# A change to a kernel

A Trainium2 kernel in raw Bass. Each change is traced through the code before it is run; then its result is given, and at the end why.

## The inputs

From the reference program:

~~~python
D_MODEL = 1024
BATCH = 1
SEQ = 256
DEPTH = 2
ATTN_HEADS = 8
HEAD_DIM = 64
ATTN_WIDTH = ATTN_HEADS * HEAD_DIM
CONV_GROUPS = 8
CONV_WIDTH = D_MODEL - ATTN_WIDTH
CONV_KERNEL = 31
MIX_IN = 3 * ATTN_WIDTH + 2 * CONV_WIDTH
ROPE_THETA = 10000.0
MOBA_BLOCK = 256
MOBA_TOPK = 3
MOBA_Q_CHUNK = 32
PEER_HEADS = 8
PEER_NKEYS = 128
PEER_EXPERTS = PEER_NKEYS * PEER_NKEYS
PEER_QDIM = 256
PEER_HALF = PEER_QDIM // 2
PEER_TOPK = 16
PEER_TOK_CHUNK = 128
DEEPNORM_ALPHA = (2 * DEPTH) ** 0.25
DEEPNORM_BETA = (8 * DEPTH) ** -0.25
LN_EPS = 1e-5
kernel_name = "hymba_moba_conformer_peer_deepnorm"
_drawn_inputs = setup_inputs
def setup_inputs(seed: int = 0) -> dict:
    key = jax.random.key(seed)
    ks = jax.random.split(key, 16)
    f32 = jnp.float32
    x = jax.random.normal(ks[0], (BATCH, SEQ, D_MODEL), f32)
    col_scale = jnp.concatenate([
        jnp.ones((2 * ATTN_WIDTH,), f32),
        jnp.full((ATTN_WIDTH,), DEEPNORM_BETA, f32),
        jnp.ones((2 * CONV_WIDTH,), f32)])
    w_in = jax.random.normal(ks[1], (DEPTH, D_MODEL, MIX_IN), f32) * D_MODEL ** -0.5 * col_scale
    conv_w = jax.random.normal(ks[2], (DEPTH, CONV_KERNEL, CONV_WIDTH), f32) * CONV_KERNEL ** -0.5
    conv_b = 0.01 * jax.random.normal(ks[3], (DEPTH, CONV_WIDTH), f32)
    conv_ln_g = 1.0 + 0.01 * jax.random.normal(ks[4], (DEPTH, CONV_WIDTH), f32)
    conv_ln_b = 0.01 * jax.random.normal(ks[5], (DEPTH, CONV_WIDTH), f32)
    w_out = jax.random.normal(ks[6], (DEPTH, D_MODEL, D_MODEL), f32) * D_MODEL ** -0.5 * DEEPNORM_BETA
    ln1_g = 1.0 + 0.01 * jax.random.normal(ks[7], (DEPTH, D_MODEL), f32)
    ln1_b = 0.01 * jax.random.normal(ks[8], (DEPTH, D_MODEL), f32)
    peer_wq = jax.random.normal(ks[9], (DEPTH, D_MODEL, PEER_HEADS * PEER_QDIM), f32) * D_MODEL ** -0.5
    peer_keys = jax.random.normal(ks[10], (DEPTH, PEER_HEADS, 2, PEER_NKEYS, PEER_HALF), f32) * PEER_HALF ** -0.5
    peer_u = jax.random.normal(ks[11], (DEPTH, PEER_EXPERTS, D_MODEL), f32) * D_MODEL ** -0.5
    peer_v = jax.random.normal(ks[12], (DEPTH, PEER_EXPERTS, D_MODEL), f32) * DEEPNORM_BETA
    ln2_g = 1.0 + 0.01 * jax.random.normal(ks[13], (DEPTH, D_MODEL), f32)
    ln2_b = 0.01 * jax.random.normal(ks[14], (DEPTH, D_MODEL), f32)
    return {"x": x, "w_in": w_in, "conv_w": conv_w, "conv_b": conv_b,
            "conv_ln_g": conv_ln_g, "conv_ln_b": conv_ln_b, "w_out": w_out,
            "ln1_g": ln1_g, "ln1_b": ln1_b, "peer_wq": peer_wq, "peer_keys": peer_keys,
            "peer_u": peer_u, "peer_v": peer_v, "ln2_g": ln2_g, "ln2_b": ln2_b}
def setup_inputs(seed=0):
    import zlib
    import numpy as np
    out = dict(_drawn_inputs(seed))
    spreads = {}
    factors = {'conv_b': 2.841, 'conv_ln_g': 3.419, 'conv_ln_b': 3.476}
    for name, (base, spread) in spreads.items():
        noise = np.random.default_rng([zlib.crc32(name.encode()), seed]).standard_normal(out[name].shape)
        drawn = base * np.exp(spread * noise) if base else spread * noise
        out[name] = __import__('jax').numpy.asarray(drawn.astype(out[name].dtype))
    for name, factor in factors.items():
        out[name] = (out[name] * factor).astype(out[name].dtype)
    return out
~~~

## The kernel

This version passes the check below. Parts that the changes do not touch are left out, as marked.

~~~python
from contextlib import ExitStack
import numpy as np
import concourse.bass as bass
from concourse import mybir
P = 128
SEQ, D, DEPTH = 256, 1024, 2
HEADS, DH = 8, 64
AW = HEADS * DH
CW = D - AW
TAPS = 31
PH, NK, TOPK = 8, 128, 16
HC = 2 * PH
ALPHA = (2 * DEPTH) ** 0.25
# ... lines 14 to 17 left out
TT = SEQ // P
KC = D // P
CT = CW // P
PAIRS = HEADS // 2
HALF = D // 2
AG0 = 0
QKV0 = AG0 + 2 * CT
WO0 = QKV0 + 3 * (KC // 2)
WQ0 = WO0 + KC
U0 = WQ0 + HC
V0 = U0 + NK
TILES = V0 + NK
RING = 4
HALF_TILES = U0 + NK - WQ0
UNITS = HALF_TILES // 2
RAW_RING, UNIT_SLOTS, UNIT_SEMS = 8, 8, 4
EARLY = 4
QP_BANKS = 3
BOUND_UNIT = 2.0 ** -26
LEAST = 2.0 ** -100
EXPONENT = 0x7F800000
LN_REACH = float(D) ** 0.5
HI_LEAD, LO_LEAD = 3, 2
WHI_LEAD, WLO_LEAD = 2, 1
GROUP = 8
GROUPS = SEQ // GROUP
GROUP_TILES = NK // 2 // GROUPS
TURN_GROUPS = RING // GROUP_TILES
TABLE_BLOCKS = 6
SHIFTS, SHIFTED = 4, 3
STRIP = P // SHIFTS
# ... lines 49 to 54 left out
PER_CHUNK = TAPS + 3
# ... lines 56 to 58 left out
PROBS_RING = 4
TURNS = NK // RING
LAST = TURNS - 1
TOP_GROUPS = 4
# ... lines 63 to 65 left out
PAIR_HEADS = 2
EXP_TURN, CHOSEN_TURN = 11, 13
G_TURN = TURNS // 2
A_RESTS = ((1, 1, 1, 1), (1, 1, 1, 0)) * 4
# ... lines 70 to 75 stand in the diff
WIDE, NARROW = 4, 4
WIDE_SUMS = WIDE * TOPK
SUMS = WIDE_SUMS + (TOPK - WIDE) * NARROW
assert (WIDE + 1) * (NARROW + 1) > TOPK
# ... lines 80 to 84 left out
        self.one = (self.sem, unit)
# ... lines 86 to 102 left out
    def ended(self, turn, turns=1):
        assert turn.n == turn.per_turn, (turn.n, turn.per_turn)
        self.n += turns * turn.n
def build(nc, x_in, stream, keys_t, conv_p, ln_p, rope, causal, x1_dram, out):
    f32, f32r, u32, bf16, f16 = (mybir.dt.float32, mybir.dt.float32r, mybir.dt.uint32,
                                 mybir.dt.bfloat16, mybir.dt.float16)
    ALU, ACT = mybir.AluOpType, mybir.ActivationFunctionType
    X = mybir.AxisListType.X
    ds = bass.ds
    ctx = ExitStack()
    with ctx:
        start = (nc.sbuf_base + 31) // 32 * 32
        used = [start]
        def place(name, shape, dt=f32, at=None):
            size = int(np.prod(shape[1:])) * (2 if dt in (bf16, f16) else 4)
            if at is None:
                at = used[0]
                used[0] += size
            return nc.alloc_sbuf_tensor_at(name, shape, dt, offset=at)
        raw = place("raw", [P, RING, D])
# ... lines 123 to 126 left out
        half_w = place("half_tiles", [P, RING, 2, D], f16, at=lo_at)
# ... lines 128 to 135 left out
        ident = place("ident", [P, P])
        iota = place("iota", [P, P])
        key_block = place("key_blocks", [P, 5, SEG], f16)
# ... lines 139 to 149 stand in the diff
        xt_at = used[0]
        xt = place("xt", [P, KC, 2, SEQ], f32r)
# ... lines 152 to 157 stand in the diff
        act = used[0]
        h = place("h", [P, NK * SEQ])
        assert used[0] <= nc.sbuf_top, used[0]
# ... lines 161 to 163 left out
        def inside(name, at, shape, dt=f32):
            assert at + int(np.prod(shape[1:])) * 4 <= NK * SEQ * 4
            return place(name, shape, dt, at=act + at)
# ... lines 167 to 189 left out
        spread = [inside(f"spread_taps{n}", at, [P, SHIFTS, TAP_STEPS[n], STRIP])
                  for n, at in enumerate((79872, 95232, 99328))]
        mixed = inside("mixed", 104320, [P, KC, 2, SEQ], f32r)
# ... lines 193 to 198 stand in the diff
        s_sb = inside("scores", s_at, [P, TT * HC * NK])
        t0 = s_at + TT * HC * NK * 4
        top_iu = inside("top_index_u", t0 + 2048, [P, TT, HC, TOPK], u32)
# ... lines 202 to 226 left out
        ln_sum, ln_mean, ln_squares = piece(2 * TT), piece(TT), piece(TT)
# ... lines 228 to 230 left out
        bank = [ctx.enter_context(nc.psum_tensor(f"bank{n}", [P, 512], f32)) for n in range(8)]
        acc_banks = bank[0:4]
        ring_banks = bank[4:8]
        ag_banks = [bank[2 * c:2 * c + 2] for c in range(CT)]
        conv_banks = {1: bank[5], 2: bank[7], 3: bank[6]}
        pt_bank, pv_bank = bank[4], bank[5]
        sums_bank, total_bank = bank[6], bank[7]
# ... lines 238 to 244 stand in the diff
        squared, summed_ps = signal("unit_squared", UNITS), signal("unit_sum_ps", UNITS)
        bound_made = signal("unit_bound_made", UNITS)
        unit_made, back_made = signal("unit_made", UNITS), signal("unit_back_made", UNITS)
# ... lines 248 to 250 left out
        hi_done = signal("hi_done", TILES)
        lo_done = [signal(f"lo_done{j}", TILES // RING) for j in range(RING)]
        tile_used = signal("tile_used", TILES, primed=RING)
# ... lines 254 to 284 left out
        x1_kept, x1_back = signal("x1_in_dram", TT, 16), signal("x1_back", TT, 16)
# ... lines 286 to 299 left out
        g_ps, w_done = signal("gate_matrix_ps", 2 * GROUPS), signal("w_done", 2 * GROUPS, primed=2)
        whi_done, wlo_done = signal("w_hi_done", NK), signal("w_lo_done", NK)
# ... lines 302 to 307 left out
        def whole_number(column):
            return column.bitcast(mybir.dt.int32)
        def raw_of(f):
            return early_raw[:, f, :] if f < EARLY else raw_8[:, (f - EARLY) % RAW_RING, :]
# ... lines 312 to 317 stand in the diff
            return early_in[q] if 2 * q < EARLY else unit_in[(q - EARLY // 2) % UNIT_SEMS]
        def unit_loaded(layer, q):
            before = 0 if 2 * q < EARLY else (q - EARLY // 2) // UNIT_SEMS
# ... lines 321 to 323 left out
        def _(sp):
            def load(turn, rows, j):
                sp.wait_ge(*lo_done[j](0, turn))
                sp.dma_start(raw[:, j, :], stream[ds((RING * rows + j) * P, P), :])\
                  .then_inc(*raw_in[j].one)
# ... lines 329 to 333 left out
            turns = TILES // RING
            attn, conv = WO0 // RING, WO0 // RING + 1
            for layer in range(DEPTH):
# ... lines 337 to 354 left out
                for f in range(HALF_TILES):
                    n = WQ0 + f
                    if f == 0:
                        sp.wait_ge(*normed(layer, CT))
                        sp.wait_ge(*qk_ps(layer, 4))
                    elif EARLY <= f < EARLY + RING:
                        before = n - 2 * RING
                        sp.wait_ge(*lo_done[before % RING](layer, before // RING + 1))
                    elif EARLY + RING <= f < EARLY + RAW_RING:
                        sp.wait_ge(*tile_used(layer, n - 3 * RING + 1))
                    elif f >= EARLY + RAW_RING:
                        before = n - RAW_RING
# ... lines 367 to 375 stand in the diff
                    sp.wait_ge(*x_ready(DEPTH - 1, 2 * t + c + 1))
                    sp.dma_start(out[t * P:(t + 1) * P, cols], x[:, t, cols])\
                      .then_inc(*out_done.one)
            sp.wait_ge(*out_done(0, 2 * TT))
        @block.gpsimd
        def _(pool):
# ... lines 382 to 399 left out
              .then_inc(*strips_summed.one)
            pool.wait_ge(*strips_summed(0, 2))
            nc.gpsimd.tensor_tensor(strip_sum[:, :], strip_part[:, :], diagonal(3), ALU.add)\
# ... lines 403 to 408 stand in the diff
                nc.gpsimd.tensor_scalar(x_peak[:, 3:4], x_peak[:, 2:3], LEAST, None, ALU.max)\
                  .then_inc(*x_unit.one)
                pool.wait_ge(*x_power(layer, 1))
# ... lines 412 to 414 left out
                nc.gpsimd.tensor_scalar(x_peak[:, 6:7], x_peak[:, 4:5], 2.0 ** -15, None,
                                        ALU.mult).then_inc(*x_unit.one)
                pool.wait_ge(*x_unit(layer, 4))
                nc.gpsimd.tensor_scalar(x_peak[:, 7:8], whole_number(x_peak[:, 6:7]),
                                        float(-63 << 23), None, ALU.add).then_inc(*x_unit.one)
                pool.wait_ge(*x_unit(layer, 5))
                for q in range(UNITS):
                    slot = slice(q % UNIT_SLOTS, q % UNIT_SLOTS + 1)
                    pool.wait_ge(*bound_made(layer, q + 1))
                    nc.gpsimd.tensor_scalar(whole_number(to_half[:, slot]),
                                            whole_number(bound[:, slot]), -1.0, float(191 << 23),
                                            ALU.mult, ALU.add).then_inc(*unit_made.one)
# ... lines 427 to 449 stand in the diff
                def slot_of(f):
                    return slice(f // 2 % UNIT_SLOTS, f // 2 % UNIT_SLOTS + 1)
                def half_head(f):
                    n = WQ0 + f
                    act.wait_ge(*unit_made(layer, f // 2 + 1))
                    act.wait_ge(*tile_used(layer, n - RING + 1))
                    nc.scalar.activation(half_w[:, n % RING, 0, :], raw_of(f), ACT.Copy,
                                         scale=to_half[:, slot_of(f)]).then_inc(*hi_done.one)
                def square(q):
# ... lines 459 to 461 left out
                    nc.scalar.activation(unread[:, :, :], raw_unit(q), ACT.Square,
                                         accum_out=squares[:, q % 2:q % 2 + 1])\
# ... lines 464 to 700 left out
                def w_head(i, j):
                    i, j = i + j // RING, j % RING
                    act.wait_ge(*tile_used(layer, RING * i + (V0 + j - RING + 1)))
                    nc.scalar.activation(ws[:, j, 0, :], h[:, ds(i * (RING * SEQ) + j * SEQ, SEQ)],
                                         ACT.Copy).then_inc(*whi_done.one)
                def first_w_heads():
                    act.wait_ge(*w_done(layer, GROUPS))
                    act.wait_ge(*squared(layer, UNITS))
                    for b in range(WHI_LEAD):
                        nc.scalar.activation(ws[:, b, 0, :], h[:, b * SEQ:(b + 1) * SEQ],
                                             ACT.Copy).then_inc(*whi_done.one)
                u_turn(LAST, before_last=first_w_heads)
                def v_turn(i):
# ... lines 714 to 726 stand in the diff
                act.wait_ge(*wlo_done(layer, SEG))
                act.wait_ge(*g_ps(layer, 2 * GROUPS))
                act.dma_start(ln2_g[:, :], ln_p[ds(layer * 4 + 2, 1), :].to_broadcast([P, D]))\
# ... lines 730 to 746 stand in the diff
        def _(dve):
            vec = nc.vector
            dve.wait_ge(*consts_made(0, 1))
# ... lines 750 to 753 left out
            for _ in range(2):
                dve.sem_inc(w_done.sem, 1)
            vec.memset(eps[:, :], EPS).then_inc(*eps_made.one)
            vec.memset(sums_of[:, :], BOUND_UNIT).then_inc(*sums_made.one)
# ... lines 758 to 764 left out
            for layer in range(DEPTH):
                step = Steps(dve, dve_steps, layer * DVE_STEPS, DVE_STEPS)
                def rest(turn, j):
                    turn, j = turn + j // RING, j % RING
                    dve.wait_ge(*hi_done(layer, RING * turn + (j + 1)))
                    vec.tensor_tensor(lo[:, j, :], raw[:, j, :], hi[:, j, :].bitcast(f32),
                                      ALU.subtract).then_inc(*lo_done[j].one)
# ... lines 772 to 778 stand in the diff
                def half_rest(f):
                    n, slot = WQ0 + f, f // 2 % UNIT_SLOTS
                    dve.wait_ge(*hi_done(layer, n + 1))
                    here = half_w[:, n % RING]
                    vec.scalar_tensor_tensor(here[:, 1, :], raw_of(f), to_half[:, slot:slot + 1],
                                             here[:, 0, :], ALU.mult, ALU.subtract)\
# ... lines 785 to 790 stand in the diff
                    else:
                        rest(0, n)
                def x_rests(done):
                    for t, c in ((0, 0), (0, 1), (1, 0), (1, 1)):
                        dve.wait_ge(*xt_hi(layer, done + 2 * t + c + 1))
                        src = ring_banks[2 * t + c][:, :].rearrange("p (k t) -> p k t", k=4)
                        if done:
                            here = xt_half[:, 4 * c:4 * c + 4, :, t * P:(t + 1) * P]
# ... lines 799 to 801 left out
                        else:
                            here = xt[:, 4 * c:4 * c + 4, :, t * P:(t + 1) * P]
                            vec.tensor_tensor(here[:, :, 1, :], src, here[:, :, 0, :].bitcast(f32),
                                              ALU.subtract).then_inc(*xt_lo.one)
# ... lines 806 to 816 stand in the diff
                                          ln_sum[:, 2 * t + 1:2 * t + 2], -1.0 / D,
                                          ALU.add, ALU.mult).then_inc(*ln_meaned.one)
                        dve.wait_ge(*ln_meaned(layer, TT * which + t + 1))
# ... lines 820 to 823 left out
                    def scaled_shift(t):
                        dve.wait_ge(*ln_root(layer, TT * which + t + 1))
# ... lines 826 to 1002 left out
                def peak_of(n, table):
                    dve.wait_ge(*ln1_in(layer, 2))
                    vec.tensor_reduce(x_peak[:, n:n + 1], table[:, :], X, ALU.max,
# ... lines 1006 to 1011 stand in the diff
                vec.tensor_scalar(x_peak[:, 4:5].bitcast(u32), x_peak[:, 3:4].bitcast(u32),
                                  EXPONENT, None, ALU.bitwise_and).then_inc(*x_power.one)
                bound_of(0)
# ... lines 1015 to 1187 left out
                def gated(seg, i, k, slot=0):
                    one_hot, gated_a = gate_slots[seg][slot]
                    dve.wait_ge(*hot_done(layer, seg * GROUPS + TURN_GROUPS * i + (k + 1)))
                    vec.tensor_tensor(
# ... lines 1192 to 1197 left out
                        ALU.mult).then_inc(*gated_done.one)
                def gate_block(seg, i, k):
                    dve.wait_ge(*g_ps(layer, seg * GROUPS + TURN_GROUPS * i + (k + 1)))
# ... lines 1201 to 1214 stand in the diff
                        afters = [(seg, i, k + 1)] if k + 1 < TURN_GROUPS else following
                        for slot, after in enumerate(afters):
                            if not (next_made and k == 0):
                                one_hots(*after, slot)
                        for j in range(GROUP_TILES):
                            rest_beside(seg, i, GROUP_TILES * k + j)
# ... lines 1221 to 1234 stand in the diff
                    for j in range(RING):
                        u_rest(i, j)
                        if i == G_TURN - 1 and j < 2:
                            one_hots(0, 0, j, j)
                            gated(0, 0, j, j)
                dve.wait_ge(*gelu_done(layer, SEG))
                dve.sem_inc(dve_held, 1)
                for i in range(G_TURN - 2):
# ... lines 1243 to 1248 stand in the diff
                dve.sem_inc(dve_held, 1)
# ... lines 1250 to 1264 stand in the diff
        @block.tensor
        def _(pe):
            mm = nc.tensor.matmul
            for _ in range(RING):
                pe.sem_inc(tile_used.sem, 1)
# ... lines 1270 to 1272 left out
            for layer in range(DEPTH):
# ... lines 1274 to 1305 left out
                def first_by_x(n0, dsts, done, ready, clock_products, weight=weight, xt=xt,
# ... lines 1307 to 1328 left out
                    for n, dst in tiles:
                        pe.wait_ge(*lo_done[n % RING](layer, n // RING + 1))
                        for k in range(KC):
                            last = mm(dst, weight(1, n % RING, k), xt[:, k, 0, :], start=False,
                                      stop=k == KC - 1)
                        last.then_inc(*tile_used.one)
                def tokens_by_tile(t, slot, stationary, chunks, banks, first, final):
                    for n, (k, col, c) in enumerate(chunks):
                        dst, cols = banks[c][:, :], slice(col, col + HALF)
# ... lines 1338 to 1341 left out
                        last = mm(dst, stationary(1, t, k), hi[:, slot, cols], start=False,
                                  stop=end)
                    return last
                def by_tile(slot, stationary, chunks, banks, first, final):
# ... lines 1346 to 1354 stand in the diff
                    for j in range(RING):
                        wait(j)
                        last = piece_of(0, j, halves)
                    last.then_inc(*first_summed.one)
                    for c in range(2):
                        for j in range(RING):
                            last = piece_of(1, j, halves[c:c + 1])
                            if c == 1:
                                last.then_inc(*tile_used.one)
                            elif j == RING - 1:
                                last.then_inc(*half_summed.one)
# ... lines 1366 to 1369 left out
                model_banks = [[acc_banks[2 * t], acc_banks[2 * t + 1]] for t in range(TT)]
# ... lines 1371 to 1585 left out
                gates_beside(TURNS - G_TURN - 2, 1)
                for j in range(RING):
                    if j % GROUP_TILES == 0:
                        gate_matrices(0, TURNS - G_TURN - 1, j // GROUP_TILES)
# ... lines 1590 to 1614 stand in the diff
    cos, sin = np.cos(ang), np.sin(ang)
    both = np.stack([np.concatenate([cos, cos], 1), np.concatenate([-sin, sin], 1)], 1)
    return both.reshape(TT, P, 2, DH).transpose(1, 0, 2, 3).astype(np.float32)
def causal_table():
    tri = np.where(np.arange(P)[None, :] <= np.arange(P)[:, None], 0.0, MASKED)
    return np.concatenate([tri, np.zeros((P, P)), tri], 1).astype(np.float32)
def kernel(x, w_in, conv_w, conv_b, conv_ln_g, conv_ln_b, w_out, ln1_g, ln1_b,
# ... lines 1622 to 1625 left out
    L = DEPTH
# ... lines 1627 to 1630 left out
    stream = np.concatenate([ag.reshape(L, -1, D), qkv.reshape(L, -1, D), w_out,
# ... lines 1632 to 1651 left out
~~~

## The check

Each version is built for the chip and then run in the instruction-level simulator with its race detector on. The run must end, and the outputs must be finite and agree with the reference within bounds. A version can fail by a data race, a semaphore race, a deadlock, NaN or inf, wrong values, a read of memory that it has not written, or a refusal by the build. The simulator fills memory that was never written with NaN and refuses most reads of bytes that still belong to an earlier tile. The race detector takes semaphore waits and drains, with what follows from them, as order. Queue order serves between TensorE's matmuls and transposes, except in the row-tile case below; on another engine it does not order a compute instruction's write after an earlier compute instruction's read, whatever the distance. It also counts as data races, when nothing orders them, two engines on one PSUM bank and 32-partition quadrant, reads included; two matmuls from different row tiles of one tiling mode into one bank and quadrant; and two Pool instructions in which different Q7 cores both read or both write the same 16 partitions, the cores being counted from each operand's start partition. A wait on an engine's compute instruction covers its earlier compute instructions. Most reads of SBUF or PSUM bytes last written under another tensor's name are refused, padding included.

## Change 1, to the kernel above

~~~diff
--- before.py
+++ after.py
@@ -70,6 +70,13 @@
 B_RESTS = ((1, 1, 1, 1),) * 4
 C_RESTS = (0, 1, 0, 1, 0, 1, 0, 1) * 2
 MATCH_SUMS = 4
+V_TILES = NK // 2
+V_GROUPS = V_TILES // RING
+V_TURN = TURNS - V_GROUPS
+V_RAW_GROUPS, V_SLOTS = 3, 4
+V_RAW = V_RAW_GROUPS * RING
+V_AHEAD = 2
+X_ADDED_AT = (5, 6)
 PARTS = 2
 GATE_UNIT = 2.0 ** 15
 SEG = NK // 2
@@ -139,11 +146,15 @@
         gate_part = place("gate_part", [P, GROUPS, PARTS, GROUP, 2], f16)
         pad = used[0]
         sums_of = place("bound_sums", [P, P], bf16)
-        bound = place("unit_bound", [P, UNIT_SLOTS])
+        bound = place("unit_bound", [P, UNITS])
         to_half = place("to_half", [P, UNIT_SLOTS])
         from_half = place("from_half", [P, UNIT_SLOTS])
         x_peak = place("x_peak", [P, 8])
         ident_h = place("ident_h", [P, P], f16)
+        v_bound = place("v_bound", [P, 2 * V_SLOTS])
+        v_to_half, v_back = place("v_to_half", [P, 2 * V_SLOTS]), place("v_back", [P, 2 * V_SLOTS])
+        w_unit = place("w_unit", [P, 8])
+        v_squares = place("v_squares", [P, 8])
         squares = place("unit_squares", [P, 2])
         assert used[0] <= pad + 1152
         used[0] = pad + 1152
@@ -152,6 +163,8 @@
         xt_half = place("xt_half", [P, KC, 2, SEQ], f16, at=xt_at + KC * SEQ * 4)
         unread = place("squares_unread", [P, 2, D], bf16, at=xt_at)
         ws = place("w_split", [P, RING, 2, SEQ], f32r, at=xt_at)
+        w_half = place("w_half", [P, RING, 2, SEQ], f16, at=xt_at + KC * SEQ * 4)
+        v_unread = place("v_squares_unread", [P, 2, D], bf16, at=xt_at + KC * SEQ * 4 + 4096)
         ones = place("ones", [P, P])
         ident_b, tri = place("ident_b", [P, P], bf16), place("causal", [P, P], bf16)
         small = place("small", [P, 160])
@@ -193,6 +206,8 @@
         res = inside("residual", 120832, [P, TT, D])
         early_raw = inside("early_raw", 36864, [P, EARLY, D])
         ln_spare = inside("ln_squares_unused", 86016, [P, D])
+        v_raw = inside("v_raw", 8192, [P, V_RAW, D])
+        v_sum = inside("v_sums", 8192 + V_RAW * D * 4, [P, TT, D])
         qp_t = inside("peer_q_t", 19968, [P, HC, SEQ])
         keys_sb = inside("keys_sb", 67584, [P, HC, NK])
         s_at = (NK * 3 // 4) * SEQ * 4
@@ -238,7 +253,16 @@
         score_banks = bank[6:8]
         def signal(name, per_layer, unit=1, primed=0):
             return Signal(ctx, nc, name, per_layer, unit, primed)
-        raw_in = [signal(f"raw_in{j}", (TILES - HALF_TILES) // RING, 16) for j in range(RING)]
+        raw_in = [signal(f"raw_in{j}", (TILES - HALF_TILES - V_TILES) // RING, 16)
+                  for j in range(RING)]
+        v_in = [signal(f"v_in{r}", RING * len(range(r, V_GROUPS, V_RAW_GROUPS)), 16)
+                for r in range(V_RAW_GROUPS)]
+        v_squared, v_summed = signal("v_squared", 2 * V_GROUPS), signal("v_sum_ps", V_GROUPS)
+        v_bound_made = signal("v_bound_made", V_GROUPS)
+        v_made, v_back_made = signal("v_to_half_made", V_GROUPS), signal("v_back_made", V_GROUPS)
+        v_out, x_added = signal("v_sums_out", 2 * TT * V_GROUPS), signal("x_added", TT)
+        u_top, w_made = signal("u_top_found", 1), signal("w_unit_made", 6)
+        reach_made = signal("x_reach_power_made", 1)
         unit_in = [signal(f"unit_in{s}", 2 * len(range(s, UNITS - EARLY // 2, UNIT_SEMS)), 16)
                    for s in range(UNIT_SEMS)]
         early_in = [signal(f"early_raw_in{q}", 2, 16) for q in range(EARLY // 2)]
@@ -312,6 +336,18 @@
         def raw_unit(q):
             first = 2 * q if 2 * q < EARLY else (2 * q - EARLY) % RAW_RING
             return (early_raw if 2 * q < EARLY else raw_8)[:, first:first + 2, :]
+        def v_place(m):
+            n = V0 + V_TILES + m
+            return n, m // RING, n % RING
+        def v_raw_of(m):
+            return v_raw[:, m % V_RAW, :]
+        def v_slot(g):
+            return slice(g % V_SLOTS, g % V_SLOTS + 1)
+        def v_accs(g):
+            first = 0 if g % 2 else 4
+            return [[bank[first + 2 * t + c] for c in range(2)] for t in range(TT)]
+        def v_sum_bank(g):
+            return bank[7 if g == 0 or g % 2 else 3][:, 0:1]
         def unit_bank(q):
             return bank[5 if q == 0 else 2 if q == 1 else 3][:, SEQ + q % 2:SEQ + q % 2 + 1]
         def unit_loads(q):
@@ -367,9 +403,31 @@
                         sp.wait_ge(*lo_done[before % RING](layer, before // RING + 1))
                     sp.dma_start(raw_of(f), stream[ds((layer * TILES + n) * P, P), :])\
                       .then_inc(*unit_loads(f // 2).one)
-                with sp.Fori(first + V0 // RING, first + turns + (layer + 1 < DEPTH)) as turn:
+                def load_v(m):
+                    n, g, _ = v_place(m)
+                    if m < V_RAW:
+                        sp.wait_ge(*wlo_done(layer, 8 + RING * (m + 1)))
+                    else:
+                        sp.wait_ge(*lo_done[n % RING](layer, (n - V_RAW) // RING + 1))
+                    sp.dma_start(v_raw_of(m), stream[ds((layer * TILES + n) * P, P), :])\
+                      .then_inc(*v_in[g % V_RAW_GROUPS].one)
+                slow = V_TILES - 2 * V_RAW
+                with sp.Fori(first + V0 // RING, first + (V0 + slow) // RING) as turn:
                     for j in range(RING):
                         load(turn, turn, j)
+                for m in range(slow, V_TILES):
+                    turn = first + (V0 + m) // RING
+                    load(turn, turn, m % RING)
+                    if m % 2 == 0:
+                        load_v((m - slow) // 2)
+                for m in range(V_RAW, V_TILES):
+                    load_v(m)
+                if layer + 1 < DEPTH:
+                    for j in range(RING):
+                        before = V0 + V_TILES - RING + j
+                        sp.wait_ge(*lo_done[j](layer, before // RING + 1))
+                        sp.dma_start(raw[:, j, :], stream[ds(((layer + 1) * TILES + j) * P, P), :])\
+                          .then_inc(*raw_in[j].one)
             for t in range(TT):
                 for c in range(2):
                     cols = slice(c * HALF, (c + 1) * HALF)
@@ -403,6 +461,8 @@
               .then_inc(*strips_summed.one)
             for layer in range(DEPTH):
                 pool.wait_ge(*peaks_found(layer, 2))
+                nc.gpsimd.tensor_scalar(w_unit[:, 0:1], x_peak[:, 0:1], x_peak[:, 1:2], LEAST,
+                                        ALU.add, ALU.max).then_inc(*w_made.one)
                 nc.gpsimd.tensor_scalar(x_peak[:, 2:3], x_peak[:, 0:1], LN_REACH, x_peak[:, 1:2],
                                         ALU.mult, ALU.add).then_inc(*x_unit.one)
                 pool.wait_ge(*x_unit(layer, 1))
@@ -427,23 +487,69 @@
                     nc.gpsimd.tensor_scalar(whole_number(from_half[:, slot]),
                                             whole_number(bound[:, slot]), x_peak[:, 7:8], None,
                                             ALU.add).then_inc(*back_made.one)
+                pool.wait_ge(*reach_made(layer, 1))
+                nc.gpsimd.tensor_scalar(w_unit[:, 3:4], whole_number(w_unit[:, 1:2]), -1.0,
+                                        float(309 << 23), ALU.mult, ALU.add).then_inc(*w_made.one)
+                pool.wait_ge(*u_top(layer, 1))
+                pool.wait_ge(*w_made(layer, 2))
+                nc.gpsimd.tensor_scalar(w_unit[:, 4:5], whole_number(w_unit[:, 2:3]), -1.0,
+                                        w_unit[:, 3:4], ALU.mult, ALU.add).then_inc(*w_made.one)
+                pool.wait_ge(*w_made(layer, 3))
+                nc.gpsimd.tensor_scalar(whole_number(w_unit[:, 5:6]), w_unit[:, 4:5],
+                                        float(250 << 23), float(1 << 23), ALU.min, ALU.max)\
+                  .then_inc(*w_made.one)
+                pool.wait_ge(*w_made(layer, 4))
+                nc.gpsimd.tensor_scalar(w_unit[:, 6:7], w_unit[:, 5:6], 1.0 / GATE_UNIT, None,
+                                        ALU.mult).then_inc(*w_made.one)
+                nc.gpsimd.tensor_scalar(w_unit[:, 7:8], whole_number(w_unit[:, 5:6]), -1.0,
+                                        float(190 << 23), ALU.mult, ALU.add)\
+                  .then_inc(*w_made.one)
                 def w_rest(i, j):
                     pool.wait_ge(*whi_done(layer, RING * i + (j + 1)))
                     nc.gpsimd.tensor_tensor(
                         ws[:, j, 1, :], h[:, ds(i * (RING * SEQ) + j * SEQ, SEQ)],
                         ws[:, j, 0, :].bitcast(f32), ALU.subtract).then_inc(*wlo_done.one)
-                with pool.Fori(0, TURNS) as i:
+                def half_w_rest(b):
+                    pool.wait_ge(*whi_done(layer, b + 1))
+                    nc.gpsimd.tensor_tensor(
+                        w_half[:, b % RING, 1, :], h[:, b * SEQ:(b + 1) * SEQ],
+                        w_half[:, b % RING, 0, :], ALU.subtract).then_inc(*wlo_done.one)
+                def v_scale(g):
+                    if g == 0:
+                        pool.wait_ge(*w_made(layer, 6))
+                    pool.wait_ge(*v_bound_made(layer, g + 1))
+                    nc.gpsimd.tensor_scalar(whole_number(v_to_half[:, v_slot(g)]),
+                                            whole_number(v_bound[:, v_slot(g)]), -1.0,
+                                            float(191 << 23), ALU.mult, ALU.add)\
+                      .then_inc(*v_made.one)
+                    nc.gpsimd.tensor_scalar(whole_number(v_back[:, v_slot(g)]),
+                                            whole_number(v_bound[:, v_slot(g)]), w_unit[:, 7:8],
+                                            None, ALU.add).then_inc(*v_back_made.one)
+                with pool.Fori(0, V_TURN - V_AHEAD) as i:
                     for j in range(RING):
                         w_rest(i, j)
+                for i in range(V_TURN - V_AHEAD, TURNS):
+                    for j in range(RING):
+                        if i < V_TURN:
+                            w_rest(i, j)
+                        else:
+                            half_w_rest(RING * i + j)
+                        g = i - (V_TURN - V_AHEAD) - 1
+                        if j == 0 and 0 <= g < V_GROUPS:
+                            v_scale(g)
         @block.scalar
         def _(act):
             act.wait_ge(*consts_made(0, 1))
             for _ in range(RING):
                 act.sem_inc(gelu_done.sem, 1)
             for layer in range(DEPTH):
-                def head(turn, j):
+                def head(turn, j, following=False):
                     turn, j = turn + j // RING, j % RING
-                    after = 0 if turn < WQ0 // RING else HALF_TILES // RING
+                    after = 0
+                    if following:
+                        after = (HALF_TILES + V_TILES) // RING
+                    elif turn >= WQ0 // RING:
+                        after = HALF_TILES // RING
                     act.wait_ge(*raw_in[j](layer, turn - after + 1))
                     act.wait_ge(*tile_used(layer, RING * turn + (j - RING + 1)))
                     nc.scalar.activation(hi[:, j, :], raw[:, j, :], ACT.Copy).then_inc(*hi_done.one)
@@ -714,13 +820,49 @@
                     for j in range(RING):
                         head(i + V0 // RING, j + HI_LEAD)
                         w_head(i, j + WHI_LEAD)
-                with act.Fori(0, G_TURN - 1) as i:
+                def half_v_head(m):
+                    n, g, slot = v_place(m)
+                    act.wait_ge(*v_made(layer, g + 1))
+                    act.wait_ge(*tile_used(layer, n - RING + 1))
+                    nc.scalar.activation(half_w[:, slot, 0, :], v_raw_of(m), ACT.Copy,
+                                         scale=v_to_half[:, v_slot(g)]).then_inc(*hi_done.one)
+                def half_w_head(b):
+                    act.wait_ge(*tile_used(layer, V0 + b - RING + 1))
+                    nc.scalar.activation(w_half[:, b % RING, 0, :], h[:, b * SEQ:(b + 1) * SEQ],
+                                         ACT.Copy).then_inc(*whi_done.one)
+                def v_square(g, pair):
+                    k = 2 * g + pair
+                    if k:
+                        act.wait_ge(*v_squared(layer, k))
+                    if g >= 2:
+                        act.wait_ge(*v_summed(layer, g - 1))
+                    act.wait_ge(*v_in[g % V_RAW_GROUPS](
+                        layer, RING * (g // V_RAW_GROUPS) + 2 * pair + 2))
+                    first = RING * (g % V_RAW_GROUPS) + 2 * pair
+                    column = 2 * (g % 2) + pair
+                    nc.scalar.activation(v_unread[:, :, :], v_raw[:, first:first + 2, :],
+                                         ACT.Square, accum_out=v_squares[:, column:column + 1])\
+                      .then_inc(*v_squared.one)
+                def v_window(i, j):
+                    b = RING * i + j
+                    if b + HI_LEAD < V_TILES:
+                        head(0, V0 + b + HI_LEAD)
+                    elif b + HI_LEAD < NK:
+                        half_v_head(b + HI_LEAD - V_TILES)
+                    if b + WHI_LEAD == V_TILES:
+                        act.wait_ge(*w_done(layer, 2 * GROUPS))
+                    if b + WHI_LEAD < V_TILES:
+                        w_head(0, b + WHI_LEAD)
+                    elif b + WHI_LEAD < NK:
+                        half_w_head(b + WHI_LEAD)
+                    g = i - (V_TURN - V_AHEAD)
+                    if j < 2 and g < V_GROUPS:
+                        v_square(g, j)
+                with act.Fori(0, V_TURN - V_AHEAD) as i:
                     v_turn(i)
-                for j in range(RING):
-                    head(G_TURN - 1 + V0 // RING, j + HI_LEAD)
-                    if j + WHI_LEAD == RING:
-                        act.wait_ge(*w_done(layer, 2 * GROUPS))
-                    w_head(G_TURN - 1, j + WHI_LEAD)
+                for i in range(V_TURN - V_AHEAD, V_TURN):
+                    for j in range(RING):
+                        v_window(i, j)
                 act.wait_ge(*x1_kept(layer, TT))
                 for t in range(TT):
                     act.dma_start(x[:, t, :], x1_dram[t * P:(t + 1) * P, :]).then_inc(*x1_back.one)
@@ -730,17 +872,14 @@
                    .then_inc(*ln2_in.one)
                 act.dma_start(ln2_b[:, :], ln_p[ds(layer * 4 + 3, 1), :].to_broadcast([P, D]))\
                    .then_inc(*ln2_in.one)
-                with act.Fori(G_TURN, LAST) as i:
-                    v_turn(i)
-                for j in range(WHI_LEAD, RING):
-                    w_head(LAST, j)
-                for j in range(HI_LEAD, RING):
-                    head(LAST + V0 // RING, j)
+                for i in range(V_TURN, TURNS):
+                    for j in range(RING):
+                        v_window(i, j)
                 nc.scalar.preload_act_table(ACT.Sqrt)
                 root(1, 0)
                 if layer + 1 < DEPTH:
-                    head(0, TILES + AG0)
-                    head(0, TILES + AG0 + 1)
+                    head(0, TILES + AG0, True)
+                    head(0, TILES + AG0 + 1, True)
                     x_head(layer + 1, 0, 0, 0)
                 root(1, 1)
         @block.vector
@@ -772,7 +911,7 @@
                 def bound_of(q):
                     dve.wait_ge(*summed_ps(layer, q + 1))
                     src = unit_bank(q)
-                    slot = slice(q % UNIT_SLOTS, q % UNIT_SLOTS + 1)
+                    slot = slice(q, q + 1)
                     vec.tensor_scalar(bound[:, slot].bitcast(u32), src.bitcast(u32), 1, EXPONENT,
                                       ALU.logical_shift_right, ALU.bitwise_and)\
                        .then_inc(*bound_made.one)
@@ -785,6 +924,43 @@
                        .then_inc(*lo_done[n % RING].one)
                     if f % 2 == 0 and 2 <= f // 2 + 1 < UNITS:
                         bound_of(f // 2 + 1)
+                    if f // 2 + 2 == UNITS and f % 2:
+                        dve.wait_ge(*bound_made(layer, UNITS))
+                        vec.tensor_reduce(w_unit[:, 2:3], bound[:, HC // 2:UNITS], X, ALU.max)\
+                           .then_inc(*u_top.one)
+                def half_v_rest(m):
+                    n, g, slot = v_place(m)
+                    dve.wait_ge(*hi_done(layer, n + 1))
+                    vec.scalar_tensor_tensor(half_w[:, slot, 1, :], v_raw_of(m),
+                                             v_to_half[:, v_slot(g)], half_w[:, slot, 0, :],
+                                             ALU.mult, ALU.subtract).then_inc(*lo_done[slot].one)
+                def v_bound_of(g):
+                    dve.wait_ge(*v_summed(layer, g + 1))
+                    vec.tensor_scalar(v_bound[:, v_slot(g)].bitcast(u32),
+                                      v_sum_bank(g).bitcast(u32), 1, EXPONENT,
+                                      ALU.logical_shift_right, ALU.bitwise_and)\
+                       .then_inc(*v_bound_made.one)
+                def v_sums_out(g, t):
+                    done = 2 * TT * (g + 1)
+                    if t == 0:
+                        dve.wait_ge(*tile_used(layer, V0 + V_TILES + RING * (g + 1)))
+                        if g < 0:
+                            dve.wait_ge(*wlo_done(layer, SEG))
+                        else:
+                            dve.wait_ge(*v_back_made(layer, g + 1))
+                            dve.wait_ge(*v_out(layer, done))
+                    for c in range(2):
+                        here, src = v_sum[:, t, c * HALF:(c + 1) * HALF], v_accs(g)[t][c][:, :]
+                        if g < 0:
+                            vec.tensor_copy(here, src).then_inc(*v_out.one)
+                        else:
+                            vec.scalar_tensor_tensor(here, src, v_back[:, v_slot(g)], here,
+                                                     ALU.mult, ALU.add).then_inc(*v_out.one)
+                def add_x(t, before):
+                    dve.wait_ge(*x1_back(layer, TT))
+                    dve.wait_ge(*v_out(layer, before))
+                    vec.scalar_tensor_tensor(v_sum[:, t, :], x[:, t, :], ALPHA, v_sum[:, t, :],
+                                             ALU.mult, ALU.add).then_inc(*x_added.one)
                 def any_rest(n):
                     if WQ0 <= n < V0:
                         half_rest(n - WQ0)
@@ -806,11 +982,16 @@
                 def layer_norm(which, gain, shift, last):
                     halves = [slice(c * HALF, (c + 1) * HALF) for c in range(2)]
                     def summed(t, c):
-                        cols = halves[c]
-                        step(vec.scalar_tensor_tensor(
-                            res[:, t, cols], x[:, t, cols], ALPHA, acc_banks[2 * t + c][:, :],
-                            ALU.mult, ALU.add,
-                            accum_out=ln_sum[:, 2 * t + c:2 * t + c + 1]))
+                        cols, sums = halves[c], acc_banks[2 * t + c][:, :]
+                        if which:
+                            step(vec.scalar_tensor_tensor(
+                                res[:, t, cols], sums, v_back[:, v_slot(V_GROUPS - 1)],
+                                v_sum[:, t, cols], ALU.mult, ALU.add,
+                                accum_out=ln_sum[:, 2 * t + c:2 * t + c + 1]))
+                        else:
+                            step(vec.scalar_tensor_tensor(
+                                res[:, t, cols], x[:, t, cols], ALPHA, sums, ALU.mult, ALU.add,
+                                accum_out=ln_sum[:, 2 * t + c:2 * t + c + 1]))
                     def centred_gain(t):
                         step.settle()
                         vec.tensor_scalar(ln_mean[:, t:t + 1], ln_sum[:, 2 * t:2 * t + 1],
@@ -1006,6 +1187,9 @@
                                       apply_absolute_value=True).then_inc(*peaks_found.one)
                 peak_of(0, ln1_g)
                 peak_of(1, ln1_b)
+                dve.wait_ge(*w_made(layer, 1))
+                vec.tensor_scalar(w_unit[:, 1:2].bitcast(u32), w_unit[:, 0:1].bitcast(u32),
+                                  EXPONENT, None, ALU.bitwise_and).then_inc(*reach_made.one)
                 pv_rests(PAIRS - 1)
                 rest(0, WQ0 - 1)
                 dve.wait_ge(*x_unit(layer, 2))
@@ -1201,14 +1385,19 @@
                     here = h_blocks[:, seg * SEG:(seg + 1) * SEG,
                                     ds(i * (TURN_GROUPS * GROUP) + k * GROUP, GROUP)]
                     src = (acc_banks, ring_banks)[seg][k % 2][:, :]
+                    scale = w_unit[:, 6:7] if seg else 1.0 / GATE_UNIT
                     vec.scalar_tensor_tensor(here, src.rearrange("p (t b) -> p b t", b=SEG),
-                                             1.0 / GATE_UNIT, here, ALU.mult, ALU.mult)\
+                                             scale, here, ALU.mult, ALU.mult)\
                        .then_inc(*w_done.one)
-                def rest_beside(seg, i, tile):
+                def rest_beside(seg, i, tile, unrolled=False):
                     if seg == 0:
                         u_rest(i + G_TURN, tile)
+                    elif unrolled and RING * i + tile + LO_LEAD >= V_TILES:
+                        half_v_rest(RING * i + tile + LO_LEAD - V_TILES)
                     else:
                         rest(i + V0 // RING, tile + LO_LEAD)
+                    if unrolled and tile == 2:
+                        v_bound_of(i - (V_TURN - V_AHEAD))
                 def turn_by_group(seg, i, following, next_made=False):
                     for k in range(TURN_GROUPS):
                         gate_block(seg, i, k)
@@ -1221,14 +1410,14 @@
                             if j == 0:
                                 for slot, after in enumerate(afters):
                                     gated(*after, slot)
-                def turn_by_pair(seg, i, following):
+                def turn_by_pair(seg, i, following, unrolled=False):
                     for k in range(TURN_GROUPS):
                         gate_block(seg, i, k)
                         after = following[k]
                         if after:
                             one_hots(*after, k)
                         for j in range(GROUP_TILES):
-                            rest_beside(seg, i, GROUP_TILES * k + j)
+                            rest_beside(seg, i, GROUP_TILES * k + j, unrolled)
                             if after and j == 0:
                                 gated(*after, k)
                 for i in range(CHOSEN_TURN + 1, G_TURN):
@@ -1243,6 +1432,7 @@
                     turn_by_pair(0, i, ((0, i + 1, 0), (0, i + 1, 1)))
                 turn_by_pair(0, G_TURN - 2, ((0, G_TURN - 1, 0), None))
                 turn_by_group(0, G_TURN - 1, [(1, 0, 0)])
+                dve.wait_ge(*w_made(layer, 6))
                 dve.wait_ge(*g_ps(layer, GROUPS + 1))
                 one_hots(1, 0, 1)
                 dve.wait_ge(*gelu_done(layer, NK))
@@ -1250,15 +1440,25 @@
                 turn_by_group(1, 0, [(1, 1, 0)], next_made=True)
                 dve.wait_ge(*wlo_done(layer, TABLE_BLOCKS))
                 turn_by_group(1, 1, [(1, 2, 0), (1, 2, 1)])
-                with dve.Fori(2, G_TURN - 1) as i:
+                with dve.Fori(2, V_TURN - V_AHEAD) as i:
                     turn_by_pair(1, i, ((1, i + 1, 0), (1, i + 1, 1)))
-                turn_by_pair(1, G_TURN - 1, (None, None))
-                with dve.Fori(G_TURN, LAST) as i:
+                i = V_TURN - V_AHEAD
+                turn_by_pair(1, i, ((1, i + 1, 0), (1, i + 1, 1)), True)
+                turn_by_pair(1, G_TURN - 1, (None, None), True)
+                for g in range(V_GROUPS):
                     for j in range(RING):
-                        rest(i + V0 // RING, j + LO_LEAD)
-                for j in range(RING - LO_LEAD):
-                    rest(LAST + V0 // RING, j + LO_LEAD)
-                dve.wait_ge(*x1_back(layer, TT))
+                        m = RING * g + j + LO_LEAD
+                        if m < V_TILES:
+                            half_v_rest(m)
+                        if j < TT:
+                            v_sums_out(g - 1, j)
+                        if j == 2 and g + V_AHEAD < V_GROUPS:
+                            v_bound_of(g + V_AHEAD)
+                        if j == 3 and g in X_ADDED_AT:
+                            add_x(X_ADDED_AT.index(g), 2 * TT * (g + 1))
+                dve.wait_ge(*x_added(layer, TT))
+                dve.wait_ge(*v_out(layer, 2 * TT * V_GROUPS))
+                dve.wait_ge(*v_back_made(layer, V_GROUPS))
                 dve.wait_ge(*ln2_in(layer, 2))
                 layer_norm(1, ln2_g, ln2_b, x_ready)
                 assert step.n == DVE_STEPS, step.n
@@ -1346,9 +1546,23 @@
                     for t in range(TT):
                         last = tokens_by_tile(t, slot, stationary, chunks, banks[t], first, final)
                     last.then_inc(*tile_used.one)
-                def last_tiles(wait, stationary):
+                def half_tokens(t, slot, columns, banks, first, final):
+                    tok = slice(t * P, (t + 1) * P)
+                    for c in columns:
+                        dst, cols = banks[c][:, :], slice(c * HALF, (c + 1) * HALF)
+                        mm(dst, w_half[:, slot, 0, tok], half_w[:, slot, 0, cols], start=first,
+                           stop=False)
+                        mm(dst, w_half[:, slot, 0, tok], half_w[:, slot, 1, cols], start=False,
+                           stop=False)
+                        last = mm(dst, w_half[:, slot, 1, tok], half_w[:, slot, 0, cols],
+                                  start=False, stop=final)
+                    return last
+                def last_tiles(wait, stationary=None):
                     halves = [(0, 0, 0), (0, HALF, 1)]
                     def piece_of(t, j, chunks):
+                        if stationary is None:
+                            return half_tokens(t, j, [c for _, _, c in chunks], model_banks[t],
+                                               j == 0, j == RING - 1)
                         return tokens_by_tile(
                             t, j, lambda part, t, k: stationary(part, t, j), chunks,
                             model_banks[t], False, j == RING - 1)
@@ -1590,25 +1804,55 @@
                     u_tile(LAST, j, 0)
                 def v_part(j):
                     return lambda part, t, k: ws[:, j, part, t * P:(t + 1) * P]
-                def v_turn(i, first=False, gates=1):
+                def v_turn(i, first=False, gates=1, final=False, sums=None):
                     for j in range(RING):
                         if gates and j % (gates * GROUP_TILES) == 0:
                             for slot in range(gates):
                                 gate_matrices(1, i, j // GROUP_TILES + slot, slot)
                         v_ready(i, j)
                         by_tile(j, v_part(j), [(0, 0, 0), (0, HALF, 1)], model_banks,
-                                first and j == 0, False)
+                                first and j == 0, final and j == RING - 1)
+                        if sums is not None and j == 2:
+                            v_sum_of(sums)
                 def v_ready(i, j):
                     pe.wait_ge(*lo_done[j](layer, i + (V0 // RING + 1)))
                     pe.wait_ge(*wlo_done(layer, RING * i + (j + 1)))
+                def v_sum_of(g):
+                    pe.wait_ge(*v_squared(layer, 2 * g + 2))
+                    if g == 1:
+                        pe.wait_ge(*v_bound_made(layer, 1))
+                    if g >= 2:
+                        pe.wait_ge(*v_out(layer, 2 * TT * (g - 1)))
+                    for pair in range(2):
+                        column = 2 * (g % 2) + pair
+                        upper = v_squares[:, column:column + 1].bitcast(bf16)[:, 1:2]
+                        last = mm(v_sum_bank(g), sums_of[:, :], upper, start=pair == 0,
+                                  stop=pair == 1)
+                    last.then_inc(*v_summed.one)
+                def half_v_turn(g):
+                    for j in range(RING):
+                        v_ready(V_TURN + g, j)
+                        for t in range(TT):
+                            last = half_tokens(t, j, range(2), v_accs(g)[t], j == 0,
+                                               j == RING - 1)
+                        last.then_inc(*tile_used.one)
+                        if j == 2 and g + V_AHEAD < V_GROUPS:
+                            v_sum_of(g + V_AHEAD)
                 pe.wait_ge(*gelu_done(layer, NK - 2))
                 v_turn(0, first=True, gates=1)
                 v_turn(1, gates=1)
-                with pe.Fori(2, G_TURN) as i:
+                with pe.Fori(2, V_TURN - V_AHEAD) as i:
                     v_turn(i, gates=2)
-                with pe.Fori(G_TURN, LAST) as i:
-                    v_turn(i, gates=0)
-                last_tiles(lambda j: v_ready(LAST, j), lambda part, t, j: v_part(j)(part, t, 0))
+                v_turn(V_TURN - 2, gates=2, sums=0)
+                v_turn(V_TURN - 1, gates=2, final=True, sums=1)
+                pe.wait_ge(*w_done(layer, 2 * GROUPS))
+                for g in range(V_GROUPS - 1):
+                    pe.wait_ge(*v_bound_made(layer, g + 2))
+                    if g:
+                        pe.wait_ge(*v_out(layer, 2 * TT * g))
+                    half_v_turn(g)
+                pe.wait_ge(*v_out(layer, 2 * TT * (V_GROUPS - 1)))
+                last_tiles(lambda j: v_ready(LAST, j))
 def rope_table():
     inv = np.power(np.float32(10000.0), -np.arange(0, DH, 2, dtype=np.float32) / DH)
     ang = np.arange(SEQ, dtype=np.float32)[:, None] * inv[None, :].astype(np.float32)
~~~

### Trace

1. Hunks in order.
- Constants: V_TILES 64, V_GROUPS 16, V_TURN 16, V_RAW 12.
- `bound` widens to 72 columns; v_bound, v_to_half, v_back, w_unit and v_squares are new.
- `w_half` and `v_unread` go over the upper half of xt; `v_raw` and `v_sum` go inside h.
- `raw_in` is resized; `v_in[3]`, v_squared, v_summed, v_bound_made, v_made, v_out, x_added, w_made, u_top and reach_made are new.
- SP: half-precision V loads and a next-layer preload.
- Pool: scale chain, half_w_rest, v_scale.
- ACT: half_v_head, half_w_head, v_square.
- DVE: half_v_rest, v_bound_of, v_sums_out, add_x, new layer_norm input, gate scale.
- PE: half_tokens, v_sum_of, half_v_turn, last_tiles.

2. Space. The pad holds sums_of 256, bound 288, to_half and from_half 64, x_peak 32, ident_h 256, v_bound, v_to_half and v_back 96, w_unit 32, v_squares 32, squares 8. The total is 1064, within `pad + 1152`. w_half is 4096 bytes at xt_at+8192, and v_unread is 4096 more, ending at 16384, the end of xt. ws ends at 8192.

3. Does v_raw land on live h blocks? Slot m starts at 8192+4096m, which is blocks 8+4m to 11+4m. `wlo_done(layer, 8 + RING * (m + 1))` for m=0 is 12, so blocks 0..11 are split. For m=11 it is 56, matching blocks 52..55. v_sum is blocks 56..63, and its first write waits `wlo_done(layer, SEG)`, 64. Half W blocks start at 64, byte 65536, where v_sum ends. The placement of ln2_g, ln2_b and x is left out; the free 8192 bytes below v_raw cannot be assigned from the printed lines.

4. Counts on raw_in. Per slot there are 7 loads before WQ0=28 and 16 for the first 64 V tiles, 23 in all; (300-144-64)/4 is 23. The slow loop runs turns 43..52, then m=40..63 gives turns 53..58. The preload waits lo_done 59. `head(0, 300, True)` gives turn 75, minus 52, plus 1, so 24: the first load of the next layer. This agrees.

5. Can SP stall itself? load_v(10) wants 52 split blocks before load m=62, which ACT needs at b=59, when blocks through 60 have been headed. load_v(11) wants 56 before load 63, needed at b=60. No cycle. Later load_v(12) waits lo_done[0] at 236//4+1=60, meaning V half tile 0 is consumed.

6. Is each v_in wait met only by the loads it names? `v_in[g % V_RAW_GROUPS]` takes all four loads of a group, 16 each. ACT waits `RING * (g // V_RAW_GROUPS) + 2 * pair + 2`. For g=0, pair=0 that is 2 completions, value 32; for pair=1 it is 4, value 64. SP issues load_v(0), (1), (2), (3) on v_in[0], each behind only raw-tile loads' waits and wlo_done 12, 16, 20, 24. None of these waits names the completion of load_v(0) or load_v(1). Nor does load_v(2) wait for v_squared. ACT reaches v_square(0,0) at i=14, when SP may long have issued all four.

7. So could value 32 come from load_v(2) and load_v(3), or from shares of all four? The Trainium skill's DMA page says completion is not FIFO per issuing engine, and that two DMAs in flight on one semaphore let a later one's engine completions fill the count of an earlier one. If all four are still in flight, the pair-0 square could then read v_raw slots 0 and 1 before they land. Its count alone does not identify the wait's increments.

8. Does a later group escape? For g=3, pair=0: the wait is for 6, value 96. load_v(12..15) wait lo_done of m=0..3, counts 60 on slots 0..3. Those order the previous group, not one load of this group against another. All four can be in flight. The pair-1 waits name the full count (g=0: 4, g=15: 24) and are sound. For contrast, `unit_in` carries two loads per unit, `signal(..., 2 * len(...))`; the printed raw_in load waits for the slot's previous lo_done, so one is in flight.

9. PSUM. v_accs(-1) is banks 0..3 and v_accs(0) is banks 4..7. v_sum_of(2) starts bank 3 during half_v_turn(0) and waits v_out 4, the copies of group -1. v_sum_of(3) uses bank 7 and waits v_out 8. half_v_turn(1) reuses bank 3 after v_bound_made 3. The sum for group 1 in bank 7 is read before half_v_turn(0) through v_bound_made 2. last_tiles uses banks 0..3 after v_out 60, groups -1..13. v_out totals 16*4=64, as declared. No bank conflict.

10. Deadlock round. Head m=4g is at i=15+g, j=1; v_scale(g) is at i=15+g, j=0; its bound comes from DVE turn g-2, j=2, after PE's v_sum_of(g), which needs v_square at i=14+g. Every link points backwards. v_bound_of(0) and (1) come in the unrolled turns 14 and 15.

11. Scale chain. w_made increments: w0, w3, w4, w5, w6, w7, six in total, each consumer waiting. u_top follows `bound_made(layer, UNITS)`. Reading columns 8..71 explains widening bound. The scalars are SBUF [P,1] and legal. v_squares columns are reused only after `v_summed(layer, g - 1)`, and v_unread after v_squared(k).

12. Weighing. Space, banks, counts and cycles close on printed lines. The pair-0 wait on v_in does not close: four DMAs share one semaphore and two are waited for. It is first met at g=0, pair=0 on ACT. The unordered read of v_raw follows from the same wait, but the ambiguous wait itself is the primary fault. The forecast is a semaphore race; the doubt is whether the detector takes same-queue DMA completions as ordered.

Verdict before the run: it fails with a semaphore race (chance of passing: 27 in 100).

### Result

The version failed with a semaphore race.

~~~text
SemaphoreRace: Activation (I-3860) waits for semaphore $104 v_in0 >= 96, which can be met by SP (I-635) (incremented it to 80), SP (I-637) (incremented it to 96) and also by SP (I-639) (incremented it to 112), SP (I-641) (incremented it to 128): on hardware the wait may pass after either.
~~~

## Trying a fix

Steps 7 and 8 found this fault. `v_in0 >= 96` is the wait of g=3, pair=0; SP's increments to 80 and 96 are `load_v(12)` and `load_v(13)`, those to 112 and 128 `load_v(14)` and `load_v(15)`. The repair must count the whole group.

~~~diff
--- before.py
+++ after.py
@@ -838,5 +838,5 @@
                         act.wait_ge(*v_summed(layer, g - 1))
                     act.wait_ge(*v_in[g % V_RAW_GROUPS](
-                        layer, RING * (g // V_RAW_GROUPS) + 2 * pair + 2))
+                        layer, RING * (g // V_RAW_GROUPS + 1)))
                     first = RING * (g % V_RAW_GROUPS) + 2 * pair
                     column = 2 * (g % 2) + pair
~~~

Both squares now wait for all four loads. The semaphore's next load follows `lo_done` of a tile whose scale depends on those squares, so it comes after the wait. For g >= 3, `load_v(4g+3)` needs the rest of V half tile 4g-9, headed at turn g+13, before the square at g+14, so no cycle appears. No semaphore or byte is added. The risk is a second fault in left-out placements or in the scale chain. Chance of passing: 66 in 100.

The patched version failed with a data race.

~~~text
RaceCondition: Single-core race (core 0)
READ(v_sums_125) without proper synchronization with prior op WRITE(v_sums_125) which is DVE instruction #1054, but this READ is only synchronized with DVE instructions through #1050.
Prior Instruction I-7899 : DVE TensorScalarPtr wait:S[v_sums_out]>=24 out=[dt.float32@v_sums_125_set:[[2048, 128], [1, 1024]]] in=[dt.float32@x_54_set:[[2048, 128], [1, 1024]], 1.4142135623730951, dt.float32@v_sums_125_set:[[2048, 128], [1, 1024]]] op0=AluOpType.mult reverse0=False op1=AluOpType.add reverse1=False apply_transpose=False is_tensor_scalar_addr=False is_scalar_tensor_tensor=True is_tensor_tensor_scan=False negate_second_output=False  update:S[x_added]++1
[cut]
~~~

### A second try, on top of the first

The first fault is gone, and a second one that it hid now shows. The prior write, I-7899, is `add_x` for t=0 in turn g=5: its `v_sums_out>=24` is 2*TT*(5+1). It rewrites `v_sum[:, 0, :]` and increments only `x_added`. DVE's next access is `v_sums_out(5, 0)` in turn 6, whose `v_out` wait is 24 again. Those 24 increments precede the add, so the READ is synchronized only through #1050, while the write is #1054. `add_x` for t=1 in turn 6 has the same slip before `v_sums_out(6, 1)`, whose turn waits for `v_out` at 28. The change brought in both. The repair must wait for `x_added` 1 before `v_sums_out(5, ...)` and 2 before `v_sums_out(6, ...)`; the branch for t=0 serves both.

~~~diff
--- before.py
+++ after.py
@@ -950,4 +950,6 @@
                             dve.wait_ge(*v_back_made(layer, g + 1))
                             dve.wait_ge(*v_out(layer, done))
+                            if g in X_ADDED_AT:
+                                dve.wait_ge(*x_added(layer, X_ADDED_AT.index(g) + 1))
                     for c in range(2):
                         here, src = v_sum[:, t, c * HALF:(c + 1) * HALF], v_accs(g)[t][c][:, :]
~~~

The indices 5 and 6 give waits of 1 and 2, each for an add that DVE issued earlier, so no deadlock arises. The second increment of `x_added` follows the wait for the first in DVE's queue, so the count is unambiguous. The final layer norm already waits for both adds. No space or semaphore is added. What remains is a third fault later in layer 0 or at the layer boundary. Chance of passing: 77 in 100.

The patched version passed the check.

The runs confirm both causes: each message went away after its patch. The patched version was not run on a chip. It cures both faults, but the first patch over-orders: the pair 0 square gives up its overlap with the loads of pair 1. "The repair must count the whole group" is too strong, as a semaphore per pair would do. `x_added` 1 before "`v_sums_out(5, ...)`" is needed only for t=0, and 2 before `v_sums_out(6, ...)` only for t=1.

## Why change 1 failed

The deciding rule, that a wait must not be open to increments it did not count unless they are ordered after it or after the counted ones, comes from the check. On a chip a square could read tiles that have not landed. Before the change, `load` waited for `lo_done`, so one load per `raw_in` semaphore was in flight.

The second rule is that a wait orders only what stands behind its own semaphore's count. An in-place update that signals elsewhere needs an explicit drain, or a wait for its own signal, for that of a later compute instruction of its engine or for what follows from such a wait, on the same engine too, except between TensorE's matmuls on one row tile. The Trainium skill's page "VectorE: DVE Perf Modes" says that DVE's pipeline flush does not make a read after a write safe. Before the change `layer_norm` took `x` straight into `res`, and there was no running `v_sum` to update twice.

The trace in hindsight. The forecast was right. Steps 6 to 8 decided it, and step 8 even has the reported wait, "the wait is for 6, value 96".

Step 12 has "first met at g=0, pair=0", but the reported wait is that of group 3. Why the wait for 32 went unreported cannot be told from the message.

Step 5's "before load m=62" skips a load: `load_v(10)` follows load 60, so load 61 is the first held, needed at b=58 with blocks through 59 headed. Still no cycle.

The trace missed the second fault: step 9 counts `v_out` for the banks, but no step asks which wait orders `add_x` before the next `v_sums_out` on the same half of `v_sum`. The second run reported it, and the patched version passed with that wait added.

Step 12 also says that space closes on printed lines, but step 3 left open what lies in the 8192 bytes below `v_raw`.

The doubt about same-queue DMA completions is settled for `load_v(12)` to `load_v(15)`: the checker does not order their increments of `v_in0`.

To carry over. When several DMAs share a semaphore, check that each wait counts every increment that is ordered neither after the wait nor after the increments it counts; a wait for the first half of a group can be mended by its own semaphore, or by the later loads held until the earlier ones have landed. When an update in place signals a semaphore of its own, check that the next access, unless both are TensorE's matmuls on one row tile, waits for that one or for a later compute instruction of the same engine, or stands behind an explicit drain or what follows from such a wait.
